# A change to a kernel

A Trainium2 kernel in Tile for eight cores. Each change is traced through the code before it is run; then its result is given, and at the end why.

## The inputs

From the reference program:

~~~python
D_MODEL = 1024
BATCH = 1
SEQ = 1024
DEPTH = 2
HEAD_DIM = 64
A_HEADS = 4
A_QK = 2 * HEAD_DIM
A_V = 2 * HEAD_DIM
A_WIDTH = A_HEADS * A_V
B_HEADS = 8
B_DIM = HEAD_DIM
B_WIDTH = B_HEADS * B_DIM
DILATED_BRANCHES = ((128, 1), (512, 4), (2048, 16))
ATTN_BLOCK = 128
EVEN_IN = 2 * A_HEADS * A_QK + A_WIDTH + 3 * B_WIDTH
C_HEADS = 4
C_DK = D_MODEL // 2 // C_HEADS
C_DV = D_MODEL // C_HEADS
C_GATE_RANK = 16
C_TAU = 16.0
C_CHUNK = 64
ODD_IN = 2 * C_HEADS * C_DK + 2 * C_HEADS * C_DV + C_GATE_RANK
FFN_HIDDEN = -(-8 * D_MODEL // (3 * 256)) * 256
N_EVEN = (DEPTH + 1) // 2
N_ODD = DEPTH // 2
EPS = 1e-6
kernel_name = "hybrid_diffattn_dilated_gla_block"
f32 = jnp.float32
_drawn_inputs = setup_float32
def setup_float32(seed: int = 0) -> dict:
    key = jax.random.key(0)
    ks = jax.random.split(key, 20)
    def w(k, shape, fan_in, gain=1.0):
        return jax.random.normal(k, shape, f32) * (gain * fan_in ** -0.5)
    return {
        "x": jax.random.normal(ks[0], (BATCH, SEQ, D_MODEL), f32),
        "c": jax.random.normal(ks[1], (BATCH, D_MODEL), f32),
        "ada_w": w(ks[2], (DEPTH, D_MODEL, 6 * D_MODEL), D_MODEL, 0.5),
        "ada_b": 0.01 * jax.random.normal(ks[3], (DEPTH, 6 * D_MODEL), f32),
        "norm_g": 1.0 + 0.02 * jax.random.normal(ks[4], (DEPTH, 4, D_MODEL), f32),
        "ev_w_in": w(ks[5], (N_EVEN, D_MODEL, EVEN_IN), D_MODEL),
        "ev_lambda": 0.1 * jax.random.normal(ks[6], (N_EVEN, 4, HEAD_DIM), f32),
        "ev_subln_g": 1.0 + 0.02 * jax.random.normal(ks[7], (N_EVEN, A_V), f32),
        "ev_w_out": w(ks[8], (N_EVEN, A_WIDTH + B_WIDTH, D_MODEL), A_WIDTH + B_WIDTH),
        "od_w_in": w(ks[9], (N_ODD, D_MODEL, ODD_IN), D_MODEL),
        "od_w_g2": w(ks[10], (N_ODD, C_GATE_RANK, C_HEADS * C_DK), C_GATE_RANK),
        "od_b_g2": 0.1 * jax.random.normal(ks[11], (N_ODD, C_HEADS * C_DK), f32),
        "od_head_g": 1.0 + 0.02 * jax.random.normal(ks[12], (N_ODD, C_DV), f32),
        "od_w_out": w(ks[13], (N_ODD, C_HEADS * C_DV, D_MODEL), C_HEADS * C_DV),
        "ffn_w_gate": w(ks[14], (DEPTH, D_MODEL, FFN_HIDDEN), D_MODEL),
        "ffn_w_up": w(ks[15], (DEPTH, D_MODEL, FFN_HIDDEN), D_MODEL),
        "ffn_w_down": w(ks[16], (DEPTH, FFN_HIDDEN, D_MODEL), FFN_HIDDEN),
    }
def setup_float32(seed=0):
    import zlib
    import numpy as np
    out = dict(_drawn_inputs(seed))
    spreads = {}
    factors = {}
    for name, (base, spread) in spreads.items():
        noise = np.random.default_rng([zlib.crc32(name.encode()), seed]).standard_normal(out[name].shape)
        drawn = base * np.exp(spread * noise) if base else spread * noise
        out[name] = __import__('jax').numpy.asarray(drawn.astype(out[name].dtype))
    for name, factor in factors.items():
        out[name] = (out[name] * factor).astype(out[name].dtype)
    return out
def setup_inputs():
    return {k: jnp.asarray(v).astype(jnp.bfloat16) for k, v in setup_float32(0).items()}
~~~

## The kernel

This version passes the check below. Parts that the changes do not touch are left out, as marked.

~~~python
import functools
import math
import numpy as np
from concourse import bass, mybir
from concourse.libnrt import (
    TRN2_NUM_CORES_PER_NODE,
    PhysicalAddress,
    get_dma_mask_from_physical,
    logical_to_physical_core_id,
)
from concourse.kernels.custom_comms.operand import DstId, remote_transfer
NODE = TRN2_NUM_CORES_PER_NODE
BF = mybir.dt.bfloat16
F32 = mybir.dt.float32
ACT = mybir.ActivationFunctionType
ALU = mybir.AluOpType
AX = mybir.AxisListType
GR = [list(range(8))]
EPS = 1e-6
D = 1024
HID = 1408
MT = HID // 128
NEG = -1.0e30
EXP_SET = "natural_log_exp_and_others"
SILU_SET = "silu_and_others"
LAM_INIT = 0.8 - 0.6 * math.exp(0.0)
def input_shard_spec():
    return {
        "ffn_w_gate": (None, None, "hbm"),
        "ffn_w_up": (None, None, "hbm"),
        "ffn_w_down": (None, "hbm", None),
        "od_w_g2": (None, None, "hbm"),
        "od_b_g2": (None, "hbm"),
    }
@functools.cache
def phys_of(par):
    return [logical_to_physical_core_id(lg, par, trn_type="TRN2") for lg in range(NODE)]
def arms(tc):
    n = NODE if phys_of(0) == phys_of(1) else 4 * NODE
    for arm in tc.SwitchCoreId([mybir.EngineType.Pool], n=n):
        ph = phys_of(arm.node_id_4 & 1)
        lg = arm.logical % NODE
        base = lg - lg % 8
        yield lg % 8, ph[lg], [ph[base + i] for i in range(8)]
# ... lines 45 to 47 left out
    for pd, dst, src in sorted(items, key=lambda it: bin(get_dma_mask_from_physical(ps, it[0])).count("1")):
# ... lines 49 to 57 left out
def exchange(tc, shared, plan_of, total, per):
    with tc.collective(replica_groups=GR, shared_outs=shared, sems=1, alternate_barrier_sems=True) as cc:
        for r, ps, ph in arms(tc):
            items = [(ph[q], dst, src) for q, dst, src in plan_of(r)]
            cc.remote_dma_fused(sends(cc.sems[0].sem, ps, items, per))
        cc.wait_inc(cc.sems[0], total, acquire=shared)
def bcast(tc, dst, src, **kw):
    with tc.collective(replica_groups=GR, shared_outs=[dst], sems=1) as cc:
        inc = cc.remote_dma_broadcast_einops(dst, src, remote_sem=cc.sems[0], **kw)
        cc.wait_inc(cc.sems[0], inc, acquire=[dst])
def const_arrays():
    i = np.arange(128)[:, None]
# ... lines 70 to 94 left out
def kernel(tc, ins, outs):
# ... lines 96 to 98 left out
    V, S, G, T = nc.vector, nc.scalar, nc.gpsimd, nc.tensor
# ... lines 100 to 106 left out
    pid = nc.partition_id()
    par = pid % 2
    from contextlib import ExitStack
    with ExitStack() as es:
        pp = es.enter_context(tc.sbuf_pool(name="persist", bufs=1))
        ps = es.enter_context(tc.psum_pool(name="psum", bufs=1))
        def PA(name, dt=F32):
            return ps.tile([128, 1024], F32, name=name, tag="A", bufs=2)
        def PB(name, shape=(128, 512), dt=F32):
            return ps.tile(list(shape), dt, name=name, tag="B", bufs=4)
        def warm(n, lhs, rhs, p=None):
            p = p or PB("warm")
            for _ in range(n):
                T.matmul(p[:, 0:rhs.shape[-1]], lhs, rhs, start=True, stop=True)
        def load(dst, src, eng=None):
            return (eng or nc.sync).dma_start(out=dst, in_=src)
        ident_f = pp.tile([128, 128], F32, name="ident_f")
        ident = pp.tile([128, 128], BF, name="ident")
        tri = pp.tile([128, 128], F32, name="tri")
        U4 = pp.tile([128, 512], BF, name="U4")
        core = pp.tile([128, 8], F32, name="core")
        cols = pp.tile([128, 72], F32, name="cols")
        mods = pp.tile([128, 2, 48], F32, name="mods")
        wg0 = pp.tile([128, 8, HID], BF, name="wg", tag="wg")
        wu0 = pp.tile([128, 8, HID], BF, name="wu", tag="wu")
        wd0 = pp.tile([128, MT, D], BF, name="wd", tag="wd")
        x_f = pp.tile([128, D], F32, name="x_f")
        x_b = pp.tile([128, D], BF, name="x_b")
        t_row = pp.tile([128, D], F32, name="t_row")
        A_row = [pp.tile([128, D], BF, name=f"A_row{i}") for i in range(2)]
        junk = pp.tile([128, D], BF, name="junk")
        diag = pp.tile([128, 128], BF, name="diag")
        hT_own = pp.tile([128, 8, 128], BF, name="hT_own")
        one1 = pp.tile([1, 1], BF, name="one1")
        epst = pp.tile([128, 1], F32, name="epst")
        def preload(which):
            tc.keep_in_program_order(S.preload_act_table_set(which))
        preload(EXP_SET)
        V.memset(epst[:], EPS)
        V.memset(one1[:], 1.0)
        def gate(dst, dep, eng=None):
            (eng or G).tensor_copy(dst[0:1], dep[0:1])
        def rstd2(ssq, name):
            b_ = pp.tile([128, 1], F32, name=name + "b", tag="rs_b", bufs=2)
            r = pp.tile([128, 1], F32, name=name, tag="rs_r", bufs=2)
            S.activation(b_[:], ssq[:, 1:2], ACT.Identity, scale=1.0 / D, bias=epst[:, 0:1])
            S.activation(r[:], ssq[:, 0:1], ACT.Ln, scale=1.0 / D, bias=b_[:, 0:1])
            S.activation(r[:], r[:], ACT.Exp, scale=-0.5)
            return r
        state = {}
        def norm_T(ssx, gcol, shcol, dst, name):
            w = PA(name + "w")
            for _ in range(6):
                T.matmul(w[:, 0:512], ident[:], x_b[:, 0:512], start=True, stop=True)
            r = rstd2(ssx, name + "r")
            S.activation(diag[:], ident[:], ACT.Copy, scale=r[:, 0:1])
            for hf in range(2):
                p = PB(f"{name}T{hf}", (128, 4, 128))
                for c in range(4):
                    T.matmul(p[:, c, :], x_b[:, (hf * 4 + c) * 128:(hf * 4 + c + 1) * 128], diag[:], start=True, stop=True)
                for c in range(hf * 4, hf * 4 + 4):
                    if hf:
                        S.activation(dst(c), p[:, c - 4, :], ACT.Identity, bias=shcol[:, c:c + 1], scale=gcol[:, c:c + 1])
                    else:
                        V.tensor_scalar(dst(c), p[:, c, :], gcol[:, c:c + 1], shcol[:, c:c + 1], ALU.mult, ALU.add)
        def post_norm(yh, arow, name, stats=True):
            ssq = pp.tile([128, 2], F32, name=name + "ssq", tag="ssq2", bufs=2)
            hs = [slice(0, 512), slice(512, 1024)]
            for h in range(2):
                S.activation(junk[:, hs[h]], yh[h][:], ACT.Square, accum_out=ssq[:, h:h + 1])
            for h in (1, 0):
                V.tensor_tensor(t_row[:, hs[h]], yh[h][:], arow[:, hs[h]], ALU.mult)
            r = rstd2(ssq, name + "r")
            ssx = pp.tile([128, 2], F32, name=name + "ssx", tag="ssx", bufs=2)
            for h in range(2):
                V.scalar_tensor_tensor(x_b[:, hs[h]], t_row[:, hs[h]], r[:, 0:1], x_f[:, hs[h]], ALU.mult, ALU.add)
                if stats:
                    S.activation(junk[:, hs[h]], x_b[:, hs[h]], ACT.Square, accum_out=ssx[:, h:h + 1])
            state["r"] = r
            return ssx
        def x_update():
            V.scalar_tensor_tensor(x_f[:], t_row[:], state["r"][:, 0:1], x_f[:], ALU.mult, ALU.add)
        def row_bcast(dst, cb, name):
            p = PA(name)
            for c in range(8):
                T.matmul(p[:, c * 128:(c + 1) * 128], cb[:, c:c + 1].to_broadcast([128, 128]), ident[:], start=True, stop=True)
            S.copy(dst[:], p[:])
        def ffn(layer, g, u, d, arow, sp, ssx, last, after=None):
            gcol = sp.tile([128, 8], F32, name=f"gcol{layer}")
            h_par = sp.tile([128, 8, 128], BF, name=f"hpar{layer}")
            dsend = sp.tile([128, D], BF, name=f"dsend{layer}")
            drecv = sp.tile([128, D], BF, name=f"drecv{layer}")
            with tc.manual_schedule(engines=order3):
                V.scalar_tensor_tensor(gcol[:], mods[:, layer, 32:40], 1.0, cols[:, layer * 32 + 16:layer * 32 + 24], ALU.add, ALU.mult)
                norm_T(ssx, gcol, mods[:, layer, 24:32], lambda c: hT_own[:, c, :], f"f{layer}")
                preload(SILU_SET)
                x_update()
                exchange(tc, [h_par[:]], lambda r: [(r ^ 1, h_par[:], hT_own[:])], 16, 16)
                acts = []
                for hi, h in enumerate((hT_own, h_par)):
                    act = sp.tile([128, MT, 128], BF, name=f"act{layer}{hi}")
                    acts.append(act)
                    for m0 in range(0, MT, 4):
                        m1 = min(m0 + 4, MT)
                        w = (m1 - m0) * 128
                        pg = PB(f"pg{layer}{hi}{m0}")
                        pu = PB(f"pu{layer}{hi}{m0}")
                        for wt, pt in ((g, pg), (u, pu)):
                            for m in range(m0, m1):
                                for k in range(8):
                                    T.matmul(pt[:, (m - m0) * 128:(m - m0 + 1) * 128], wt[:, k, m * 128:(m + 1) * 128], h[:, k, :], start=k == 0, stop=k == 7)
                        sg = sp.tile([128, 512], F32, name=f"sg{layer}{hi}{m0}", tag="sg", bufs=2)
                        S.activation(sg[:, :w], pg[:, :w], ACT.Silu)
                        V.tensor_tensor(act[:, m0:m1, :].rearrange("p m t -> p (m t)"), sg[:, :w], pu[:, :w], ALU.mult)
                        if after:
                            after(hi, m0, h_par)
                preload(EXP_SET)
                for hi in (1, 0):
                    pd = []
                    for n in range(2):
                        p = PB(f"pd{layer}{hi}{n}")
                        for m in range(MT):
                            T.matmul(p[:], acts[hi][:, m, :], d[:, m, n * 512:(n + 1) * 512], start=m == 0, stop=m == MT - 1 and hi == 1)
                        pd.append(p)
                        if hi:
                            (S.copy if n else V.tensor_copy)(dsend[:, n * 512:(n + 1) * 512], p[:])
                    if hi:
                        exchange(tc, [drecv[:]], lambda r: [(r ^ 1, drecv[:], dsend[:])], 16, 16)
                for n in range(2):
                    T.matmul(pd[n][:], ident[:], drecv[:, n * 512:(n + 1) * 512], start=False, stop=True)
                return post_norm(pd, arow, f"pf{layer}", not last)
        p1 = es.enter_context(ExitStack())
        q1 = p1.enter_context(tc.sbuf_pool(name="ph1", bufs=1))
        order4 = order3 | {mybir.EngineType.SP}
        cT = q1.tile([128, 8], BF, name="cT")
        xb = q1.tile([128, 8, D], BF, name="xb", tag="xb")
        rows = q1.tile([72, 128], F32, name="rows")
        rows_b = q1.tile([72, 128], BF, name="rows_b")
        ada_a = q1.tile([128, 8, 256], BF, name="ada_a")
        adab = q1.tile([1, 1536], BF, name="adab")
        wqk = q1.tile([128, 8, 256], BF, name="wqk")
        wv = q1.tile([128, 8, 193], BF, name="wv")
        TB = q1.tile([128, 1024], F32, name="TB")
        TA = q1.tile([128, 1024], F32, name="TA")
        lamr = q1.tile([128, 4, 64], BF, name="lamr")
        U4f = q1.tile([128, 512], F32, name="U4f", tag="sn", bufs=3)
        tbx = q1.tile([128, 1024], F32, name="tbx", tag="sn", bufs=3)
        lp = q1.tile([128, 2, 64], F32, name="lp")
        ls = q1.tile([128, 2], F32, name="ls")
        nlam = q1.tile([128, 1], F32, name="nlam")
        ce = q1.tile([128, 8], F32, name="ce")
        cs = q1.tile([128, 8], BF, name="cs")
        mr0 = q1.tile([128, 8, 3], F32, name="mr0")
        ms0 = q1.tile([128, 3], F32, name="ms0")
        ms1 = q1.tile([128, 10], F32, name="ms1")
        mr1 = q1.tile([128, 8, 10], F32, name="mr1")
        a1 = q1.tile([128, 8], F32, name="a1")
        shb = q1.tile([128, 8], BF, name="shb")
        ssq8 = q1.tile([128, 8], F32, name="ssq8")
        lr8 = q1.tile([128, 8], F32, name="lr8")
        r8 = q1.tile([128, 8], F32, name="r8")
        h1T = [q1.tile([128, 8, 512], BF, name=f"h1T{n}") for n in range(2)]
        qkb = q1.tile([128, 2], F32, name="qkb")
        vb = q1.tile([128, 193], F32, name="vb")
        qT = q1.tile([128, 1024], BF, name="qT")
        kT = q1.tile([128, 1024], BF, name="kT")
        vs = q1.tile([128, 8, 193], BF, name="vs")
        wo0 = q1.tile([128, 8, D], BF, name="wo0")
        o_send = q1.tile([128, 8, 192], BF, name="o_send")
        o_recv = q1.tile([128, 8, 192], BF, name="o_recv")
        cbs = [pp.tile([128, 8], BF, name=f"cb{i}") for i in range(4)]
        rowL1 = [pp.tile([128, D], BF, name=f"rowL1{i}") for i in range(2)]
        sub_c = pp.tile([128, 1], F32, name="sub_c")
# ... lines 280 to 283 left out
        N_ = len(items)
        live = {}
        def load_x(t):
            load(xb[:, t:t + 1], x_in[t * 128:(t + 1) * 128].rearrange("(b p) d -> p b d", p=128))
        def load_wq(o, base, wd_):
            load(wqk[:, :, o:o + wd_] if o < 256 else wv[:, :, o - 256:o - 256 + wd_], win[:, :, bass.ds(base, wd_)])
        def mod_cols(pm, i0, a, a0, b0, n):
            for m in range(n):
                for j in range(8):
                    T.matmul(pm[:, i0 + m:i0 + m + 1], a[:, j, a0 + m * 128:a0 + (m + 1) * 128], cs[:, j:j + 1], start=j == 0, stop=False)
                T.matmul(pm[:, i0 + m:i0 + m + 1], adab[0:1, b0 + m * 128:b0 + (m + 1) * 128], one1[:], start=False, stop=True)
        def square_sum(t, eng):
            jv = q1.tile([128, D], BF, name=f"jv{t}", tag="p", bufs=3)
            if eng == "S":
                S.activation(jv[:], xb[:, t, :], ACT.Square, accum_out=ssq8[:, t:t + 1])
            else:
                V.tensor_tensor_reduce(jv[:], xb[:, t, :], xb[:, t, :], 1.0, 0.0, ALU.mult, ALU.add, ssq8[:, t:t + 1])
        def rstd8(a, b, src):
            S.activation(lr8[:, a:b], src, ACT.Ln, scale=1.0 / D, bias=epst[:, 0:1])
            S.activation(r8[:, a:b], lr8[:, a:b], ACT.Exp, scale=-0.5)
        dgs = {}
        def make_dg(t):
            dgs[t] = q1.tile([128, 128], BF, name=f"dg{t}", tag="dg", bufs=5)
            V.tensor_scalar(dgs[t][:], ident[:], r8[:, t:t + 1], None, ALU.mult)
        def flip_x(t):
            for hf in range(2):
                p = PB(f"h1p{t}{hf}", (128, 4, 128))
                for c in range(4):
                    T.matmul(p[:, c, :], xb[:, t, (hf * 4 + c) * 128:(hf * 4 + c + 1) * 128], dgs[t][:], start=True, stop=True)
                (V.tensor_copy if hf else S.copy)(h1T[t // 4][:, hf * 4:hf * 4 + 4, (t % 4) * 128:(t % 4 + 1) * 128], p[:])
        def proj_qk0(n, i):
            for dst, o, sc in (((qT, 0, 0.125), (kT, 128, 1.0))[i],):
                p = PB(f"qk{o}{n}")
                for k in range(8):
                    T.matmul(p[:], wqk[:, k, o:o + 128], h1T[n][:, k, :], start=k == 0, stop=k == 7)
                S.activation(dst[:, n * 512:(n + 1) * 512], p[:], ACT.Identity, bias=qkb[:, i:i + 1], scale=sc)
        def qk_prep():
            pb1 = PB("pb1")
            for i in range(2):
                for k in range(8):
                    T.matmul(pb1[:, i:i + 1], wqk[:, k, i * 128:(i + 1) * 128], shb[:, k:k + 1], start=k == 0, stop=k == 7)
            V.tensor_scalar(qkb[:, 0:1], pb1[:, 0:1], 0.125, None, ALU.mult)
            V.tensor_copy(qkb[:, 1:2], pb1[:, 1:2])
            for k in range(8):
                V.tensor_scalar(wqk[:, k, :], wqk[:, k, :], a1[:, k:k + 1], None, ALU.mult)
        def v_prep():
            pb2 = PB("pb2")
            for k in range(8):
                T.matmul(pb2[:, 0:193], shb[:, k:k + 1].to_broadcast([128, 128]), wv[:, k, :], start=k == 0, stop=k == 7)
            V.tensor_copy(vb[:], pb2[:, 0:193])
            V.memset(vb[:, 128:129], 1.0)
            for k in range(8):
                V.tensor_scalar(wv[:, k, :], wv[:, k, :], a1[:, k:k + 1], None, ALU.mult)
        def proj_v0(t):
            p = PB(f"vp{t}", (128, 2, 193))
            for i in range(2):
                for k in range(8):
                    T.matmul(p[:, i, :], h1T[t // 4][:, k, (t % 4 + i) * 128:(t % 4 + i + 1) * 128], wv[:, k, :], start=k == 0, stop=k == 7)
            V.tensor_tensor(vs[:, t:t + 2, :], p[:], vb[:].unsqueeze(1).to_broadcast([128, 2, 193]), ALU.add)
        def att_scores(i):
# ... lines 344 to 350 left out
            sn = t_row if i % 5 == 3 else x_f if i % 5 == 4 else q1.tile([128, 1024], F32, name=f"sn{qb}{hb}", tag="sn", bufs=3)
            nm = q1.tile([128, 1], F32, name=f"nm{qb}{hb}", tag="nm", bufs=4)
            V.tensor_tensor_reduce(sn[:, :nk], sp_[:, :nk], tab[:, 896 - qb * 128:1024], -1.0, 3.0e38, ALU.add, ALU.min, nm[:])
            live[i] = (sn, nm)
        def att_exp(i):
            qb, hd = items[i]
            nk = (qb + 1) * 128
            sn, nm = live[i]
            pr_ = junk if i % 4 == 3 else q1.tile([128, 1024], BF, name=f"p{qb}{hd}", tag="p", bufs=3)
            S.activation(pr_[:, :nk], sn[:, :nk], ACT.Exp, bias=nm[:], scale=-1.0)
            live[i] = pr_
        def att_flip(i):
            qb, hd = items[i]
            pr_ = live[i]
            ptp = PB(f"ptp{qb}{hd}", (128, 8, 128), BF)
            for b in range(qb + 1):
                T.transpose(ptp[:, b, :], pr_[:, b * 128:(b + 1) * 128], ident[:])
            pt = q1.tile([128, 8, 128], BF, name=f"pt{qb}{hd}", tag="pt", bufs=3)
            if hd and qb % 2:
                V.tensor_copy(pt[:, :qb + 1, :], ptp[:, :qb + 1, :])
            else:
                S.copy(pt[:, :qb + 1, :], ptp[:, :qb + 1, :])
            live[i] = pt
        def att_out(i):
# ... lines 375 to 382 left out
            if hd:
                rc = q1.tile([128, 2], F32, name=f"rc{qb}", tag="rc", bufs=4)
# ... lines 385 to 387 left out
        def mods_rest(m):
            pm1 = PB(f"pm1{m}")
            mod_cols(pm1, 0, ada_r, m * 128, 256 + m * 128, 2)
            V.tensor_copy(ms1[:, m:m + 2], pm1[:, 0:2])
        def att_step(s_):
            if s_ + 3 < N_:
                att_scores(s_ + 3)
            if s_ + 1 < N_:
                att_flip(s_ + 1)
            att_out(s_)
            if s_ + 3 < N_:
                att_exp(s_ + 3)
        def row_cols(i):
            l, which = i // 2, i % 2
            V.scalar_tensor_tensor(cbs[i][:], mods[:, l, 16 + 24 * which:24 + 24 * which], 1.0,
                                   cols[:, l * 32 + 8 + 16 * which:l * 32 + 16 + 16 * which], ALU.add, ALU.mult)
        def make_row(i, dst):
            row_bcast(dst[:], cbs[i], f"rb{i}")
        G.iota(TA[:], pattern=[[-1, 1024]], base=896, channel_multiplier=1, allow_small_or_imprecise_dtypes=True)
        with tc.manual_schedule(engines=order4):
            V.memset(rows_b[:], 0.0)
            V.memset(wv[:, :, 128:129], 0.0)
            load(cT[:], ins["c"][0].rearrange("(p j) -> p j", j=8))
            load(ident_f[:], id_d[:, :])
            load_x(0)
            load(ada_a[:], ins["ada_w"][0].rearrange("(p j) n -> p j n", j=8)[:, :, bass.ds(pid * 256, 256)])
            load(adab[:, 0:256], ins["ada_b"][0:1, bass.ds(pid * 256, 256)])
            load(x_b[:], x_in[bass.ds(pid * 128, 128), :])
            load_x(1)
            load_x(2)
            load(core[:], core_d[bass.ds(pid, 1), :].to_broadcast([128, 8]))
            load(rows_b[0:64, :], ins["norm_g"].rearrange("l i (c p) -> (l i c) p", p=128))
            load(rows_b[64:65, :], ins["ev_subln_g"][:, :])
            load(rows_b[65:67, :], ins["od_head_g"][0].rearrange("(c p) -> c p", p=128))
            load_wq(0, 0 + pid * 64, 64)
            load_wq(64, 1536 + pid * 64, 64)
            S.activation(ce[:], cT[:], ACT.Exp, scale=-1.0)
            V.tensor_scalar(ce[:], ce[:], 1.0, None, ALU.add)
            V.reciprocal(ce[:], ce[:])
            V.tensor_tensor(cs[:], ce[:], cT[:], ALU.mult)
# ... lines 428 to 438 left out
        G.affine_select(out=TA[:], in_=TA[:], pattern=[[-1, 1024]], compare_op=ALU.is_ge, fill=NEG, base=896, channel_multiplier=1)
        with tc.manual_schedule(engines=order4):
# ... lines 441 to 443 left out
            load_x(4)
            load_wq(128, 512 + pid * 64, 64)
            load_wq(192, 2048 + pid * 64, 64)
            for t in range(5, 8):
                load_x(t)
            load_wq(256, 1024 + hd2, 128)
            load_wq(385, 2560 + pid * 64, 64)
            load(TB[:], mb_d[:, :])
            G.tensor_tensor(TB[:], TB[:], tbx[:], ALU.add)
            load(lamr[:], ins["ev_lambda"][:, :, :].to_broadcast([128, 4, 64]))
            load(adab[:, 256:768], ins["ada_b"][0:1, bass.ds(2048 + pid * 512, 512)])
            load(adab[:, 768:1536], ins["ada_b"][1:2, bass.ds(pid * 768, 768)])
            load(tri[:], m_d[:, :])
            load(U4f[:], u_d[:, :])
            square_sum(1, "S")
# ... lines 459 to 488 left out
            ada_r = q1.tile([128, 8, 1280], BF, name="ada_r", tag="xb")
# ... lines 490 to 511 left out
            for s_ in range(N_):
# ... lines 513 to 517 left out
                if s_ == 12:
                    V.tensor_tensor(lp[:], lamr[:, 0::2, :], lamr[:, 1::2, :], ALU.mult)
                    V.reduce_sum(ls[:], lp[:], AX.X)
                    S.activation(ls[:], ls[:], ACT.Exp)
                    V.tensor_tensor(nlam[:], ls[:, 1:2], ls[:, 0:1], ALU.subtract)
                    V.tensor_scalar(nlam[:], nlam[:], -LAM_INIT, None, ALU.add)
                    V.tensor_scalar(sub_c[:], cols[:, 64:65], 1.0 - LAM_INIT, None, ALU.mult)
        bcast(tc, o_recv[:], o_send[:], rearrange="R p S f -> S p R f")
        ya = q1.tile([128, 4, 128], BF, name="ya", tag="sn", bufs=3)
        s4 = q1.tile([128, 4], F32, name="s4")
        yb = q1.tile([128, 8, 128], BF, name="yb", tag="p", bufs=3)
        yT = q1.tile([128, 8, 128], BF, name="yT", tag="pt", bufs=3)
        G.tensor_copy(yb[:, 4:8, :].rearrange("p a (b c) -> p (a b) c", b=2), o_recv[:, :, 128:192])
        for a, b in ((0, 4), (4, 8), (8, 11)):
            gate(wd0[:, a, 0:1], o_recv[:, 0, 0:1])
            load(wd0[:, a:b], ins["ffn_w_down"][0, a * 128:b * 128].rearrange("(c p) n -> p c n", p=128))
        with tc.manual_schedule(engines=order3):
            V.tensor_copy(mods[:, 0, 16:48].rearrange("p (r f) -> p r f", r=8), mr1[:, :, 0:4])
            V.tensor_copy(mods[:, 1, :].rearrange("p (r f) -> p r f", r=8), mr1[:, :, 4:10])
            for i in range(4):
                row_cols(i)
            make_row(0, A_row[0])
            warm(5, ident[:], o_send[:].rearrange("p a b -> p (a b)")[:, 0:512])
            V.tensor_copy(x_f[:], x_b[:])
            V.scalar_tensor_tensor(ya[:], o_recv[:, 1::2, 0:128], nlam[:, 0:1], o_recv[:, 0::2, 0:128], ALU.mult, ALU.add)
            for h in range(4):
                if h < 2:
                    S.activation(junk[:, 0:128], ya[:, h, :], ACT.Square, accum_out=s4[:, h:h + 1])
                else:
                    V.tensor_tensor_reduce(junk[:, 128 * h:128 * h + 128], ya[:, h, :], ya[:, h, :], 1.0, 0.0, ALU.mult, ALU.add, s4[:, h:h + 1])
            S.activation(s4[:], s4[:], ACT.Ln, scale=1.0 / 128, bias=epst[:, 0:1])
            S.activation(s4[:], s4[:], ACT.Exp, scale=-0.5)
            yp1 = PB("yp1", (128, 4, 128), BF)
            for c in range(4):
                T.transpose(yp1[:, c, :], yb[:, 4 + c, :], ident[:])
            V.tensor_copy(yT[:, 4:8, :], yp1[:])
            for h in range(4):
                V.tensor_scalar(yb[:, h, :], ya[:, h, :], s4[:, h:h + 1], None, ALU.mult)
            py = [PB(f"py{n}") for n in range(2)]
            for n in range(2):
                for k in range(4, 8):
                    T.matmul(py[n][:], yT[:, k, :], wo0[:, k, n * 512:(n + 1) * 512], start=k == 4, stop=False)
            yp0 = PB("yp0", (128, 4, 128), BF)
            for c in range(4):
                T.transpose(yp0[:, c, :], yb[:, c, :], ident[:])
            V.tensor_scalar(yT[:, 0:4, :], yp0[:], sub_c[:, 0:1], None, ALU.mult)
            for n in range(2):
                for k in range(4):
                    T.matmul(py[n][:], yT[:, k, :], wo0[:, k, n * 512:(n + 1) * 512], start=False, stop=k == 3)
            ssx = post_norm(py, A_row[0], "pa0")
        p1.close()
        q2 = es.enter_context(tc.sbuf_pool(name="ph2", bufs=1, reuse_waits="tile"))
        od = q2.tile([128, 8, 1552], BF, name="od")
        wo1 = [q2.tile([128, 4, D], BF, name=f"wo1{i}") for i in range(2)]
        wg1 = q2.tile([128, 8, HID], BF, name="wg1")
        wg2b = q2.tile([17, 256], BF, name="wg2b")
        odw = ins["od_w_in"][0].rearrange("(c p) n -> p c n", p=128)
        def load_ph2(h_par):
            dep = h_par[:, 0, 0:1]
# ... lines 577 to 581 left out
            for i in range(2):
                gate(wo1[i][:, 0, 0:1], dep)
                load(wo1[i][:], ins["od_w_out"][0].rearrange("(c p) n -> p c n", p=128)[:, bass.ds((1 - par) * 4 if i else par * 4, 4), :])
            for a in range(0, 8, 2):
                gate(wg1[:, a, 0:1], dep)
                load(wg1[:, a:a + 2], ins["ffn_w_gate"][1, a * 128:(a + 2) * 128].rearrange("(c p) n -> p c n", p=128))
        def after0(hi, m0, h_par):
            if hi == 0 and m0 == 4:
                load_ph2(h_par)
            if hi == 1:
                n_ = 1 + m0 // 4
                make_row(n_, (A_row + rowL1)[n_])
        with tc.sbuf_pool(name="f0", bufs=1) as sp0:
            ssx = ffn(0, wg0, wu0, wd0, A_row[1], sp0, ssx, False, after0)
        wu1 = pp.tile([128, 8, HID], BF, name="wu1", tag="wu")
        wd1 = pp.tile([128, MT, D], BF, name="wd1", tag="wd")
        with tc.sbuf_pool(name="gla", bufs=1) as g:
            gcol = g.tile([128, 8], F32, name="gcolo")
            V.scalar_tensor_tensor(gcol[:], mods[:, 1, 8:16], 1.0, cols[:, 32:40], ALU.add, ALU.mult)
            LR = g.tile([128, 4, 514], BF, name="LR")
            at = g.tile([128, 2, 2, 128], BF, name="at")
            glT = g.tile([32, 2, 128], BF, name="glT")
            G.memset(LR[:], 0.0)
            G.memset(at[:], 0.0)
            G.memset(glT[:], 1.0)
            h_par = g.tile([128, 8, 128], BF, name="hpo")
            with tc.manual_schedule(engines=order3):
                norm_T(ssx, gcol, mods[:, 1, 0:8], lambda c: hT_own[:, c, :], "o1")
                exchange(tc, [h_par[:]], lambda r: [(r ^ 1, h_par[:], hT_own[:])], 16, 16)
            hs = (hT_own, h_par)
            pgl = PB("pgl", (128, 2, 128))
            pz = PB("pz", (128, 2, 256))
            az = g.tile([128, 2, 256], F32, name="az")
            la = g.tile([128, 2, 256], BF, name="la")
            gq = g.tile([128, 2, 2, 128], BF, name="gq")
            gk = g.tile([128, 2, 2, 128], BF, name="gk")
            gv = g.tile([128, 2, 512], BF, name="gv")
            sr = g.tile([128, 2, 512], F32, name="sr")
            E = g.tile([128, 2, 2, 4, 128], BF, name="E")
            E3 = g.tile([128, 2, 2, 128], BF, name="E3")
            kE = g.tile([128, 2, 2, 128], BF, name="kE")
            kn = g.tile([128, 2, 2, 128], BF, name="kn")
            bR = g.tile([128, 2, 2], F32, name="bR")
            Dk = g.tile([128, 2, 2], F32, name="Dk")
            aD = g.tile([128, 2, 2], F32, name="aD")
            LS = g.tile([128, 514], BF, name="LS")
            qB = g.tile([128, 2, 2, 128], BF, name="qB")
            qt = g.tile([128, 2, 2, 128], BF, name="qt")
            kt = g.tile([128, 2, 2, 128], BF, name="kt")
            kU = g.tile([128, 2, 2, 128], BF, name="kU")
            ko = g.tile([128, 2, 2, 64], BF, name="ko")
            qo = g.tile([128, 2, 2, 64], BF, name="qo")
            ax = g.tile([128, 2, 2, 128], BF, name="ax")
            am = g.tile([128, 3, 2, 2], F32, name="am")
            fD = g.tile([128, 2, 2], F32, name="fD")
            ss = g.tile([128, 2, 2], F32, name="ss")
            ro = g.tile([128, 2, 2], F32, name="ro")
            go = g.tile([128, 2, 512], BF, name="go")
            gT = g.tile([128, 2, 4, 128], BF, name="gT")
            gR = g.tile([128, 4, 128], BF, name="gR")
            def glow(s_):
                for k in range(8):
                    T.matmul(pgl[0:16, s_, :], od[:, k, 1536:1552], hs[s_][:, k, :], start=k == 0, stop=k == 7)
                V.tensor_copy(glT[0:16, s_, :], pgl[0:16, s_, :])
            def gates(s_):
                T.matmul(pz[:, s_, :], glT[0:17, s_, :], wg2b[:], start=True, stop=True)
                S.activation(az[:, s_, :], pz[:, s_, :], ACT.Abs)
                S.activation(az[:, s_, :], az[:, s_, :], ACT.Exp, scale=-1.0)
                S.activation(az[:, s_, :], az[:, s_, :], ACT.Ln, bias=1.0)
            def log_decay(s_):
                V.scalar_tensor_tensor(la[:, s_, :], pz[:, s_, :], 0.0, az[:, s_, :], ALU.min, ALU.subtract)
            def qk_mm(p, s_, o, h):
                for k in range(8):
                    T.matmul(p[:, h, :], od[:, k, o + h * 128:o + (h + 1) * 128], hs[s_][:, k, :], start=k == 0, stop=k == 7)
            def proj_qk(nm_, s_, o, dst, sc):
                p = PB(f"p{nm_}{s_}", (128, 2, 128))
                for h in range(2):
                    qk_mm(p, s_, o, h)
                V.tensor_scalar(dst[:, :, s_, :], p[:], sc, None, ALU.mult)
            def proj_v(s_):
                p = PB(f"pv{s_}")
                for k in range(8):
                    T.matmul(p[:], hs[s_][:, k, :], od[:, k, 512:1024], start=k == 0, stop=k == 7)
                V.tensor_copy(gv[:, s_, :], p[:])
            def proj_r(s_):
                p = PB(f"prr{s_}")
                for k in range(8):
                    T.matmul(p[:], hs[s_][:, k, :], od[:, k, 1024:1536], start=k == 0, stop=k == 7)
                S.activation(sr[:, s_, :], p[:], ACT.Silu)
            def state_plan(r):
                return [(q, LR[:, r // 2], LS[:]) for q in range(8) if q % 2 == r % 2 and q != r]
            E4 = g.tile([128, 2, 2, 128], BF, name="E4")
            with tc.manual_schedule(engines=order3):
# ... lines 675 to 686 left out
                pb = [ps.tile([128, 2, 4, 128], F32, name=f"pb{h}", tag="A", bufs=2) for h in range(2)]
# ... lines 688 to 758 left out
                def inter(s_):
                    for h in range(2):
                        for q in (2, 1, 0):
                            qc = g.tile([128, 128], BF, name=f"qc{s_}{q}{h}", tag="qc", bufs=6)
                            V.tensor_scalar(qc[:], qB[:, h, s_, :], am[:, q, h, s_:s_ + 1], None, ALU.mult)
                            T.matmul(po[s_][:, h * 256:(h + 1) * 256], qc[:], LR[:, q, h * 256:(h + 1) * 256], start=False, stop=q == 0 and h == 1)
                def stats(s_):
                    for h in range(2):
                        S.activation(junk[:, 0:256], po[s_][:, h * 256:(h + 1) * 256], ACT.Square, accum_out=ss[:, s_, h:h + 1])
                    S.activation(ro[:, s_, :], ss[:, s_, :], ACT.Ln, scale=1.0 / 256, bias=epst[:, 0:1])
                    S.activation(ro[:, s_, :], ro[:, s_, :], ACT.Exp, scale=-0.5)
                def gated(s_):
                    for h in range(2):
                        V.scalar_tensor_tensor(go[:, s_, h * 256:(h + 1) * 256], po[s_][:, h * 256:(h + 1) * 256], ro[:, s_, h:h + 1],
                                               sr[:, s_, h * 256:(h + 1) * 256], ALU.mult, ALU.mult)
                def flip_g(s_):
                    pgt = PB(f"pgt{s_}", (128, 4, 128), BF)
                    for f in range(4):
                        T.transpose(pgt[:, f, :], go[:, s_, f * 128:(f + 1) * 128], ident[:])
                    V.tensor_scalar(gT[:, s_, 0::2, :], pgt[:, 0::2, :], cols[:, 65:66], None, ALU.mult)
                    S.activation(gT[:, s_, 1::2, :], pgt[:, 1::2, :], ACT.Copy, scale=cols[:, 66:67])
# ... lines 780 to 782 left out
                yo = [PB(f"yo{n}") for n in range(2)]
                warm(4, ident[:], gv[:, 0], yo[0])
                gated(1)
                flip_g(1)
                exchange(tc, [gR[:]], lambda r: [(r ^ 1, gR[:], gT[:, 1])], 16, 16)
                for a, b in ((0, 3), (3, 6), (6, 9), (9, 11)):
                    gate(wd1[:, a, 0:1], gR[:, 0, 0:1])
                    load(wd1[:, a:b], ins["ffn_w_down"][1, a * 128:b * 128].rearrange("(c p) n -> p c n", p=128))
                stats(0)
                gated(0)
                warm(3, ident[:], gv[:, 0], yo[0])
                flip_g(0)
                x_update()
                for src, w_ in ((gT[:, 0], wo1[0]), (gR, wo1[1])):
                    for n in range(2):
                        for f in range(4):
                            T.matmul(yo[n][:], src[:, f, :], w_[:, f, n * 512:(n + 1) * 512], start=f == 0 and w_ is wo1[0], stop=f == 3 and w_ is wo1[1])
                ssx = post_norm(yo, rowL1[0], "pa1")
        with tc.sbuf_pool(name="f1", bufs=1) as sp1:
            every = sp1.tile([128, 7, D], BF, name="every")
            G.memset(every[:], 0.0)
            ffn(1, wg1, wu1, wd1, rowL1[1], sp1, ssx, True)
            oview = out[0].rearrange("(r p) f -> p r f", p=128)
            load(oview[:, 0], x_b[:])
            with tc.collective(replica_groups=GR, shared_outs=[every[:]], sems=1, alternate_barrier_sems=True) as cc:
                for r, ps_, ph in arms(tc):
                    if r:
                        cc.remote_dma_fused(sends(cc.sems[0].sem, ps_, [(ph[0], every[:, r - 1], x_b[:])], 8))
                    else:
                        cc.wait_entry_barrier(synchronizes=[every[:]])
                        cc.wait_inc(cc.sems[0], 56, acquire=[every[:]])
# ... lines 814 to 816 left out
~~~

## The check

Each version is built for the chip and then run in the instruction-level simulator with its race detector on. The run must end, and the outputs must be finite and agree with the reference within bounds. A version can fail by a data race, a semaphore race, a deadlock, NaN or inf, wrong values, a read of memory that it has not written, or a refusal by the build. The simulator fills memory that was never written with NaN and refuses most reads of bytes that still belong to an earlier tile. Tile gives a tile its slot at its first write; tiles of one tag take their slots in the order in which the code first writes them, while other ready work may be reordered; a deadlock over slots is found when the kernel is built.

## Change 1, to the kernel above

~~~diff
--- before.py
+++ after.py
@@ -135,7 +135,8 @@
         t_row = pp.tile([128, D], F32, name="t_row")
         A_row = [pp.tile([128, D], BF, name=f"A_row{i}") for i in range(2)]
         junk = pp.tile([128, D], BF, name="junk")
-        diag = pp.tile([128, 128], BF, name="diag")
+        diag = pp.tile([128, 2, 128], BF, name="diag")
+        z_b = pp.tile([128, D], BF, name="z_b")
         hT_own = pp.tile([128, 8, 128], BF, name="hT_own")
         one1 = pp.tile([1, 1], BF, name="one1")
         epst = pp.tile([128, 1], F32, name="epst")
@@ -146,61 +147,79 @@
         V.memset(one1[:], 1.0)
         def gate(dst, dep, eng=None):
             (eng or G).tensor_copy(dst[0:1], dep[0:1])
-        def rstd2(ssq, name):
-            b_ = pp.tile([128, 1], F32, name=name + "b", tag="rs_b", bufs=2)
-            r = pp.tile([128, 1], F32, name=name, tag="rs_r", bufs=2)
-            S.activation(b_[:], ssq[:, 1:2], ACT.Identity, scale=1.0 / D, bias=epst[:, 0:1])
-            S.activation(r[:], ssq[:, 0:1], ACT.Ln, scale=1.0 / D, bias=b_[:, 0:1])
+        hs2 = [slice(0, 512), slice(512, 1024)]
+        state = {}
+        def col(name):
+            return pp.tile([128, 1], F32, name=name, tag="col", bufs=12)
+        def post_rstd(yh, name, half=lambda h: None):
+            q_ = [col(f"{name}q{h}") for h in range(2)]
+            b_ = col(name + "b")
+            r = pp.tile([128, 1], F32, name=name + "r", tag="rs_r", bufs=2)
+            S.activation(junk[:, hs2[0]], yh[0][:], ACT.Square, accum_out=q_[0][:])
+            half(0)
+            S.activation(b_[:], q_[0][:], ACT.Identity, scale=1.0 / D, bias=epst[:, 0:1])
+            S.activation(junk[:, hs2[1]], yh[1][:], ACT.Square, accum_out=q_[1][:])
+            half(1)
+            S.activation(r[:], q_[1][:], ACT.Ln, scale=1.0 / D, bias=b_[:, 0:1])
             S.activation(r[:], r[:], ACT.Exp, scale=-0.5)
             return r
-        state = {}
-        def norm_T(ssx, gcol, shcol, dst, name):
+        def post_norm(yh, arow, name, s0):
+            a_ = [col(f"{name}a{h}") for h in range(2)]
+            c_ = [col(f"{name}c{h}") for h in range(2)]
+            jd = pp.tile([128, 512], BF, name=name + "jd", tag="jd")
+            def half(h):
+                V.tensor_tensor(z_b[:, hs2[h]], yh[h][:], arow[:, hs2[h]], ALU.mult)
+                V.tensor_tensor_reduce(jd[:], z_b[:, hs2[h]], x_b[:, hs2[h]], 1.0, 0.0, ALU.mult, ALU.add, a_[h][:])
+            r = post_rstd(yh, name, half)
+            for h in range(2):
+                S.activation(junk[:, hs2[h]], z_b[:, hs2[h]], ACT.Square, accum_out=c_[h][:])
+            t2, rx = col(name + "t"), col(name + "x")
+            V.tensor_scalar(t2[:], a_[0][:], a_[1][:, 0:1], 2.0, ALU.add, ALU.mult)
+            V.scalar_tensor_tensor(t2[:], c_[0][:], r[:, 0:1], t2[:], ALU.mult, ALU.add)
+            S.activation(rx[:], c_[1][:], ACT.Identity, scale=r[:, 0:1], bias=t2[:, 0:1])
+            S.activation(rx[:], rx[:], ACT.Relu, scale=r[:, 0:1], bias=s0)
+            S.activation(rx[:], rx[:], ACT.Ln, scale=1.0 / D, bias=epst[:, 0:1])
+            S.activation(rx[:], rx[:], ACT.Exp, scale=-0.5)
+            state["r"], state["rx"] = r, rx
+        def norm_T(gcol, shcol, dst, name):
+            r, rx = state["r"], state["rx"]
             w = PA(name + "w")
-            for _ in range(6):
-                T.matmul(w[:, 0:512], ident[:], x_b[:, 0:512], start=True, stop=True)
-            r = rstd2(ssx, name + "r")
-            S.activation(diag[:], ident[:], ACT.Copy, scale=r[:, 0:1])
+            for _ in range(7):
+                T.matmul(w[:, 0:512], ident[:], z_b[:, 0:512], start=True, stop=True)
+            V.tensor_scalar(diag[:, 0, :], ident[:], rx[:, 0:1], None, ALU.mult)
+            V.tensor_scalar(diag[:, 1, :], ident[:], rx[:, 0:1], r[:, 0:1], ALU.mult, ALU.mult)
             for hf in range(2):
                 p = PB(f"{name}T{hf}", (128, 4, 128))
                 for c in range(4):
-                    T.matmul(p[:, c, :], x_b[:, (hf * 4 + c) * 128:(hf * 4 + c + 1) * 128], diag[:], start=True, stop=True)
+                    cs_ = slice((hf * 4 + c) * 128, (hf * 4 + c + 1) * 128)
+                    T.matmul(p[:, c, :], x_b[:, cs_], diag[:, 0, :], start=True, stop=False)
+                    T.matmul(p[:, c, :], z_b[:, cs_], diag[:, 1, :], start=False, stop=True)
                 for c in range(hf * 4, hf * 4 + 4):
                     if hf:
                         S.activation(dst(c), p[:, c - 4, :], ACT.Identity, bias=shcol[:, c:c + 1], scale=gcol[:, c:c + 1])
                     else:
                         V.tensor_scalar(dst(c), p[:, c, :], gcol[:, c:c + 1], shcol[:, c:c + 1], ALU.mult, ALU.add)
-        def post_norm(yh, arow, name, stats=True):
-            ssq = pp.tile([128, 2], F32, name=name + "ssq", tag="ssq2", bufs=2)
-            hs = [slice(0, 512), slice(512, 1024)]
-            for h in range(2):
-                S.activation(junk[:, hs[h]], yh[h][:], ACT.Square, accum_out=ssq[:, h:h + 1])
-            for h in (1, 0):
-                V.tensor_tensor(t_row[:, hs[h]], yh[h][:], arow[:, hs[h]], ALU.mult)
-            r = rstd2(ssq, name + "r")
-            ssx = pp.tile([128, 2], F32, name=name + "ssx", tag="ssx", bufs=2)
-            for h in range(2):
-                V.scalar_tensor_tensor(x_b[:, hs[h]], t_row[:, hs[h]], r[:, 0:1], x_f[:, hs[h]], ALU.mult, ALU.add)
-                if stats:
-                    S.activation(junk[:, hs[h]], x_b[:, hs[h]], ACT.Square, accum_out=ssx[:, h:h + 1])
-            state["r"] = r
-            return ssx
         def x_update():
-            V.scalar_tensor_tensor(x_f[:], t_row[:], state["r"][:, 0:1], x_f[:], ALU.mult, ALU.add)
+            s0 = col("s0")
+            V.scalar_tensor_tensor(x_f[:], z_b[:], state["r"][:, 0:1], x_f[:], ALU.mult, ALU.add)
+            V.tensor_copy(x_b[:], x_f[:])
+            S.activation(junk[:], x_b[:], ACT.Square, accum_out=s0[:])
+            return s0[:, 0:1]
         def row_bcast(dst, cb, name):
             p = PA(name)
             for c in range(8):
                 T.matmul(p[:, c * 128:(c + 1) * 128], cb[:, c:c + 1].to_broadcast([128, 128]), ident[:], start=True, stop=True)
             S.copy(dst[:], p[:])
-        def ffn(layer, g, u, d, arow, sp, ssx, last, after=None):
+        def ffn(layer, g, u, d, arow, sp, last, after=None):
             gcol = sp.tile([128, 8], F32, name=f"gcol{layer}")
             h_par = sp.tile([128, 8, 128], BF, name=f"hpar{layer}")
             dsend = sp.tile([128, D], BF, name=f"dsend{layer}")
             drecv = sp.tile([128, D], BF, name=f"drecv{layer}")
             with tc.manual_schedule(engines=order3):
                 V.scalar_tensor_tensor(gcol[:], mods[:, layer, 32:40], 1.0, cols[:, layer * 32 + 16:layer * 32 + 24], ALU.add, ALU.mult)
-                norm_T(ssx, gcol, mods[:, layer, 24:32], lambda c: hT_own[:, c, :], f"f{layer}")
+                norm_T(gcol, mods[:, layer, 24:32], lambda c: hT_own[:, c, :], f"f{layer}")
                 preload(SILU_SET)
-                x_update()
+                s0 = x_update()
                 exchange(tc, [h_par[:]], lambda r: [(r ^ 1, h_par[:], hT_own[:])], 16, 16)
                 acts = []
                 for hi, h in enumerate((hT_own, h_par)):
@@ -234,7 +253,14 @@
                         exchange(tc, [drecv[:]], lambda r: [(r ^ 1, drecv[:], dsend[:])], 16, 16)
                 for n in range(2):
                     T.matmul(pd[n][:], ident[:], drecv[:, n * 512:(n + 1) * 512], start=False, stop=True)
-                return post_norm(pd, arow, f"pf{layer}", not last)
+                if not last:
+                    post_norm(pd, arow, f"pf{layer}", s0)
+                    return
+                def half(h):
+                    V.tensor_tensor(t_row[:, hs2[h]], pd[h][:], arow[:, hs2[h]], ALU.mult)
+                r = post_rstd(pd, f"pf{layer}", half)
+                for h in range(2):
+                    V.scalar_tensor_tensor(x_b[:, hs2[h]], t_row[:, hs2[h]], r[:, 0:1], x_f[:, hs2[h]], ALU.mult, ALU.add)
         p1 = es.enter_context(ExitStack())
         q1 = p1.enter_context(tc.sbuf_pool(name="ph1", bufs=1))
         order4 = order3 | {mybir.EngineType.SP}
@@ -525,9 +551,8 @@
         bcast(tc, o_recv[:], o_send[:], rearrange="R p S f -> S p R f")
         ya = q1.tile([128, 4, 128], BF, name="ya", tag="sn", bufs=3)
         s4 = q1.tile([128, 4], F32, name="s4")
-        yb = q1.tile([128, 8, 128], BF, name="yb", tag="p", bufs=3)
+        yb = q1.tile([128, 4, 128], BF, name="yb", tag="p", bufs=3)
         yT = q1.tile([128, 8, 128], BF, name="yT", tag="pt", bufs=3)
-        G.tensor_copy(yb[:, 4:8, :].rearrange("p a (b c) -> p (a b) c", b=2), o_recv[:, :, 128:192])
         for a, b in ((0, 4), (4, 8), (8, 11)):
             gate(wd0[:, a, 0:1], o_recv[:, 0, 0:1])
             load(wd0[:, a:b], ins["ffn_w_down"][0, a * 128:b * 128].rearrange("(c p) n -> p c n", p=128))
@@ -537,20 +562,21 @@
             for i in range(4):
                 row_cols(i)
             make_row(0, A_row[0])
-            warm(5, ident[:], o_send[:].rearrange("p a b -> p (a b)")[:, 0:512])
+            warm(4, ident[:], o_send[:].rearrange("p a b -> p (a b)")[:, 0:512])
             V.tensor_copy(x_f[:], x_b[:])
+            yp1 = PB("yp1", (128, 4, 128), BF)
+            for c in range(8):
+                lo = c % 2 * 64
+                T.transpose(yp1[lo:lo + 64, c // 2, :], o_recv[:, c, 128:192], ident[:])
+            S.copy(yT[:, 4:8, :], yp1[:])
             V.scalar_tensor_tensor(ya[:], o_recv[:, 1::2, 0:128], nlam[:, 0:1], o_recv[:, 0::2, 0:128], ALU.mult, ALU.add)
             for h in range(4):
-                if h < 2:
+                if h == 3:
                     S.activation(junk[:, 0:128], ya[:, h, :], ACT.Square, accum_out=s4[:, h:h + 1])
                 else:
-                    V.tensor_tensor_reduce(junk[:, 128 * h:128 * h + 128], ya[:, h, :], ya[:, h, :], 1.0, 0.0, ALU.mult, ALU.add, s4[:, h:h + 1])
+                    V.tensor_tensor_reduce(junk[:, 128 * h + 128:128 * h + 256], ya[:, h, :], ya[:, h, :], 1.0, 0.0, ALU.mult, ALU.add, s4[:, h:h + 1])
             S.activation(s4[:], s4[:], ACT.Ln, scale=1.0 / 128, bias=epst[:, 0:1])
             S.activation(s4[:], s4[:], ACT.Exp, scale=-0.5)
-            yp1 = PB("yp1", (128, 4, 128), BF)
-            for c in range(4):
-                T.transpose(yp1[:, c, :], yb[:, 4 + c, :], ident[:])
-            V.tensor_copy(yT[:, 4:8, :], yp1[:])
             for h in range(4):
                 V.tensor_scalar(yb[:, h, :], ya[:, h, :], s4[:, h:h + 1], None, ALU.mult)
             py = [PB(f"py{n}") for n in range(2)]
@@ -564,7 +590,7 @@
             for n in range(2):
                 for k in range(4):
                     T.matmul(py[n][:], yT[:, k, :], wo0[:, k, n * 512:(n + 1) * 512], start=False, stop=k == 3)
-            ssx = post_norm(py, A_row[0], "pa0")
+            post_norm(py, A_row[0], "pa0", ms0[:, 2:3])
         p1.close()
         q2 = es.enter_context(tc.sbuf_pool(name="ph2", bufs=1, reuse_waits="tile"))
         od = q2.tile([128, 8, 1552], BF, name="od")
@@ -592,7 +618,7 @@
                 n_ = 1 + m0 // 4
                 make_row(n_, (A_row + rowL1)[n_])
         with tc.sbuf_pool(name="f0", bufs=1) as sp0:
-            ssx = ffn(0, wg0, wu0, wd0, A_row[1], sp0, ssx, False, after0)
+            ffn(0, wg0, wu0, wd0, A_row[1], sp0, False, after0)
         wu1 = pp.tile([128, 8, HID], BF, name="wu1", tag="wu")
         wd1 = pp.tile([128, MT, D], BF, name="wd1", tag="wd")
         with tc.sbuf_pool(name="gla", bufs=1) as g:
@@ -606,7 +632,8 @@
             G.memset(glT[:], 1.0)
             h_par = g.tile([128, 8, 128], BF, name="hpo")
             with tc.manual_schedule(engines=order3):
-                norm_T(ssx, gcol, mods[:, 1, 0:8], lambda c: hT_own[:, c, :], "o1")
+                norm_T(gcol, mods[:, 1, 0:8], lambda c: hT_own[:, c, :], "o1")
+                s0 = x_update()
                 exchange(tc, [h_par[:]], lambda r: [(r ^ 1, h_par[:], hT_own[:])], 16, 16)
             hs = (hT_own, h_par)
             pgl = PB("pgl", (128, 2, 128))
@@ -792,16 +819,15 @@
                 gated(0)
                 warm(3, ident[:], gv[:, 0], yo[0])
                 flip_g(0)
-                x_update()
                 for src, w_ in ((gT[:, 0], wo1[0]), (gR, wo1[1])):
                     for n in range(2):
                         for f in range(4):
                             T.matmul(yo[n][:], src[:, f, :], w_[:, f, n * 512:(n + 1) * 512], start=f == 0 and w_ is wo1[0], stop=f == 3 and w_ is wo1[1])
-                ssx = post_norm(yo, rowL1[0], "pa1")
+                post_norm(yo, rowL1[0], "pa1", s0)
         with tc.sbuf_pool(name="f1", bufs=1) as sp1:
             every = sp1.tile([128, 7, D], BF, name="every")
             G.memset(every[:], 0.0)
-            ffn(1, wg1, wu1, wd1, rowL1[1], sp1, ssx, True)
+            ffn(1, wg1, wu1, wd1, rowL1[1], sp1, True)
             oview = out[0].rearrange("(r p) f -> p r f", p=128)
             load(oview[:, 0], x_b[:])
             with tc.collective(replica_groups=GR, shared_outs=[every[:]], sems=1, alternate_barrier_sems=True) as cc:
~~~

### Trace

Step 1. The hunks, in order.
- Persist tiles: `diag` becomes [128, 2, 128] BF. `z_b` [128, D] BF is new.
- `rstd2` goes, with tags `rs_b`, `ssq2`, `ssx`. `col` (tag "col", bufs=12), `post_rstd`, a new `post_norm` and tile `jd` (tag "jd") come in.
- `norm_T` applies two diagonals and accumulates two matmuls per block in a PB bank.
- `x_update` now also writes `x_b` and a squared sum `s0`.
- `ffn`: no `ssx` argument; the last layer has its own tail.
- Phase 1 end: `yb` shrinks to four blocks. The G copy goes, and eight transposes read `o_recv` directly into halves of `yp1`. The `junk` slices shift.
- `post_norm(py, A_row[0], "pa0", ms0[:, 2:3])`.
- gla: `x_update` moves up behind `norm_T`; `s0` is passed on.

Step 2. Algebra of `post_norm`. With z = y·arow, |x + r z|² = s0 + 2r(x·z) + r²|z|². The code has t2 = (a0+a1)·2, then c0·r + t2, then rx = c1·r + t2, then Relu(r·rx + s0). That is r²(c0+c1) + 2r(a0+a1) + s0, followed by Ln with 1/D and eps, then Exp at -0.5. It matches. `norm_T` forms rx·x + rx·r·z by the two diagonals, also right.

Step 3. Do the paired matmuls in `norm_T` spoil each other? `p` is (128, 4, 128) F32, 2 KiB, one bank. For c=0: start=True on `x_b`, then start=False on `z_b` adds. For c=1, start=True clears the bits of the whole bank, but block 0 is already complete and its data stay. The Trainium skill on PSUM says that only bits are cleared. c=3 is the same. Closed.

Step 4. The transposes of `o_recv`. For c=0: `yp1[0:64, 0, :]` from [128, 64]; c=5: `yp1[64:128, 2, :]`; c=7: `yp1[64:128, 3, :]`. The old copy put `o_recv[:, 2a+b, 128:192]` in columns b·64.. of block 4+a, and its transpose has the same rows. The contraction spans all 128 partitions, so no two row tiles meet, and output starts are 0 and 64. The destination is BF like the source, the run is 128 even. `S.copy` then reads all of `yp1`. The acquire of `bcast` covers `o_recv`, and `ya` already reads it straight. Closed.

Step 5. `junk` slices: h=0,1,2 on V take 128:256, 256:384, 384:512; h=3 on S takes 0:128. Disjoint. `yb` blocks 0 to 3 are all written by the `tensor_scalar` loop before the `yp0` transposes.

Step 6. Who writes `ms0[:, 2:3]`? The write is in left-out lines. `ada_a` gives 256 columns, hence two columns of `ms0`; the third of `mr0`/`ms0` is consistent with the squared sum of the own rows. It cannot be settled and is not counted as a fault.

Step 7. Freshness of `x_b`. At pa0 it holds the own rows, and `x_f` is copied from it. `norm_T` f0 reads x_b and z_b; `x_update` then writes `x_f` and `x_b`, with the write behind the matmul reads tracked by Tile. pf0 reads this `x_b` and rewrites `z_b` after `x_update` has read it. gla repeats it with pf0's r before pa1. Layer 1 updates `x_f`, then its tail writes `x_b` from `t_row` and `x_f`. Every residual is added once.

Step 8. Tag "col": post_norm takes nine (q 2, b, a 2, c 2, t, x), `x_update` one. Counting from 0, the first s0 is tile 9 and pf0 uses tiles 10 to 18. Tile 9's slot passes on only after pf0 has read it. Tile 20 takes that of tile 8 (the first rx), read in `norm_T` f0. The second s0 is tile 19, and its slot passes on only after pa1 has read it. No slot cycle. `rs_r` with two slots is likewise safe.

Step 9. Operands: two pointer scalars in `diag[:, 1, :]` are both F32. `tensor_tensor_reduce` has BF output and F32 accumulator, as `square_sum` has. Square on S after the SILU preload is not a data hazard. Fine.

Step 10. Space. Does phase 1 still fit when `z_b` and `jd` get slots while `ph1` is open? `p1.close()` comes after pa0, so both pools stand together. The scarcity is hinted at by the attention code, which borrows `t_row`, `x_f` and `junk` as extra "sn" and "p" buffers. Bytes per partition, slots padded to 32:
Persist, after the change: ident_f 512, ident 256, tri 512, U4 1024, core 32, cols 288, mods 384 = 3008. wg, wu, wd 22528 each = 67584, running 70592. x_f 4096, x_b 2048, t_row 4096, A_row 4096, junk 2048 → 86976. diag 512, z_b 2048, hT_own 2048 → 91584. one1, epst 64, cbs 128, rowL1 4096, sub_c 32 → 95904. jd 1024, col 12·32 = 384, rs_r 64 → 97376.

Step 11. ph1: cT 32, tag xb 20480 (`ada_r`, 8·1280·2), rows 512, rows_b 256, ada_a 4096, adab 3072, wqk 4096, wv 3104 → 35648. TB, TA 8192, lamr 512, sn 3·4096 = 12288, lp 512 → 57152. ls, nlam, ce, cs 128, mr0 96, ms0 32, ms1 64, mr1 320, a1, shb 64, ssq8, lr8, r8 96 → 57952. h1T 16384, qkb 32, vb 800, qT, kT 4096, vs 3104, wo0 16384 → 98752. o_send, o_recv 6144, p 6144, dg 1280, nm 128, pt 6144, rc 128, s4 32 → 118752.
The sum is 97376 + 118752 = 216128.

Step 12. The limit: the Trainium skill's SBUF page gives 224 KiB less 16 KiB of descriptor scratch, about 208 KiB, here taken as 212992. The sum is over by 3136. Does that disagree with the passing code? Before the change: minus 256 (diag), 2048 (z_b), 1024 (jd), 384 (col), plus 192 (rs_b, ssq2, ssx at two slots each) gives 212608, which is 384 under the limit. So the earlier version fits with almost nothing spare, and any tiles in the left-out lines only narrow that. The growth is 3520. The shrunken `yb` frees nothing, since tag "p" is sized by its largest tile, 2048. `t_row` stays for the last tail. No other line in the diff gives memory back.

Step 13. Could the new tiles go where dead ph1 tiles were? `rows` or `ada_a` are dead by then, but without `offset=` a slot is shared only by tiles of one tag within one pool, and `z_b`, `jd` and `col` are in "persist". `ph2` with gla is smaller than ph1 and not the peak. Unseen set-up lines could alter the scratch size, which leaves some doubt.

Step 14. The dataflow, order and arithmetic hold up as printed. The fault to expect is about 3 KiB too much SBUF while persist and ph1 coexist, met when the kernel is built, before anything runs. Forecast: refusal for lack of space. Should the space suffice after all, the riskiest access would be `ms0[:, 2:3]`, whose writer is unseen.

Verdict before the run: the build refuses it (chance of passing: 25 in 100).

### Result

The version was refused by the build.

~~~text
ValueError: Not enough space for pool "ph1" with 115.96875 kb per partition, max_allocated=0 in MemoryType.SB. There was 112.75 kb per partition left
Pool allocated at kernel.py:312
~~~

## Trying a fix

Steps 10 to 13 found this fault. The message's 115.96875 kb for pool "ph1" is step 11's 118752 bytes; 112.75 kb left is 115456, so 3296 are missing. `rowL1` holds 4096 bytes in "persist", yet its printed writes come only from `after0`, after `p1.close()`. "ph2" can hold it.

~~~diff
--- before.py
+++ after.py
@@ -302,5 +302,4 @@
         o_recv = q1.tile([128, 8, 192], BF, name="o_recv")
         cbs = [pp.tile([128, 8], BF, name=f"cb{i}") for i in range(4)]
-        rowL1 = [pp.tile([128, D], BF, name=f"rowL1{i}") for i in range(2)]
         sub_c = pp.tile([128, 1], F32, name="sub_c")
         win = ins["ev_w_in"][0].rearrange("(c p) n -> p c n", p=128)
@@ -598,4 +597,5 @@
         wg1 = q2.tile([128, 8, HID], BF, name="wg1")
         wg2b = q2.tile([17, 256], BF, name="wg2b")
+        rowL1 = [q2.tile([128, D], BF, name=f"rowL1{i}") for i in range(2)]
         odw = ins["od_w_in"][0].rearrange("(c p) n -> p c n", p=128)
         def load_ph2(h_par):
~~~

The move leaves 119552 bytes for "ph1", 800 more than it asks. "ph2" grows to 68352; with about 41312 printed bytes of "gla" that is 109664, so the later peak fits. The rows are first written in `ffn(0, ...)` and last read in `ffn(1, ...)`, while "ph2" is open. Remaining risks are a left-out use of `rowL1` in phase 1, the unseen writer of `ms0[:, 2:3]`, and any race or value fault that the refusal hid. Chance of passing: 77 in 100.

The patched version passed the check.

The run confirms that both pools, and "ph2" with `rowL1` in it, now fit, and that no race, deadlock or wrong value was hidden; the patched version was not run on a chip. The patch cures the fault: the space needed while "ph1" is open really falls. It keeps all of the change and adds the two rows to "ph2". No other printed place needs mending.

## Why change 1 failed

Pools that are open together each need their full size in every partition. The rule shows in the build's message and in the scopes of `pp` and `q1`; the Trainium skill's SBUF size table gives the limit of about 208 KiB after the DMA scratch. Before the change, 224 spare bytes were all that protected these lines, and the change enlarged "persist" by 3520.

On a chip. The build refuses this version, so no program exists and nothing reaches a chip.

The trace in hindsight. The forecast was right. Steps 10 to 12 decided it, and the ph1 sum of step 11 is exact.

False in size only: step 12's limit "212992" is 160 bytes over the 212832 that the message implies with step 10's total of 97376. Step 11's sum "216128" and step 12's "212608" stand. So step 12's "over by 3136" should be 3296, and "384 under the limit" should be 224. The 160 bytes lie in a slightly lower limit. The growth of 3520 is exact.

Step 13's doubt about the scratch size is settled by the message, which gives the space that was really left for "ph1". Step 6 left the writer of `ms0[:, 2:3]` open; the patch does not touch that read, and the patched version passed the check.

To carry over. When a change adds tiles to a pool that stays open beside a nearly full one, add both pools in padded bytes, count every slot of a tag, and credit a shrunken tile only if it was the largest of its tag.
